# A change to a kernel

A Trainium2 kernel in raw Bass. Each change is traced through the code before it is run; then its result is given, and at the end why.

## The inputs

From the reference program:

~~~python
D_MODEL = 1024
BATCH = 1
SEQ = 1024
DEPTH = 2
HEAD_DIM = 64
N_MIXERS = 2
A_Q_HEADS = 16
A_KV_HEADS = 4
A_HALF_WINDOW = 128
B_GROUPS = ((128, 1), (512, 4), (2048, 16))
B_Q_HEADS = 8
B_KV_HEADS = 2
D_FF = -(-8 * D_MODEL // (3 * 256)) * 256
A_QKV = (A_Q_HEADS + 2 * A_KV_HEADS) * HEAD_DIM
B_QKV = len(B_GROUPS) * (B_Q_HEADS + 2 * B_KV_HEADS) * HEAD_DIM
A_OUT = A_Q_HEADS * HEAD_DIM
B_OUT = B_Q_HEADS * HEAD_DIM
N_A_LAYERS = (DEPTH + 1) // 2
N_B_LAYERS = DEPTH // 2
RMS_EPS = 1e-6
NEG = -1e30
DEPTH_2 = 1
MIX_WIDTH = D_MODEL
SSM_WIDTH = MIX_WIDTH // 2
CONV_WIDTH = MIX_WIDTH - SSM_WIDTH
SSM_GROUP = 16
SSM_N_GROUPS = SSM_WIDTH // SSM_GROUP
SSM_STATE = 64
CONV_HEAD_DIM = 64
CONV_N_HEADS = CONV_WIDTH // CONV_HEAD_DIM
CONV_K = 3
DT_MIN = 0.001
DT_MAX = 0.1
EPS = 1e-6
IN_COLS = 2 * SSM_WIDTH + 4 * CONV_WIDTH
_drawn_inputs = setup_inputs
def setup_inputs(seed=0):
    out = dict(first_inputs(seed))
    for name, value in second_inputs(seed + 1).items():
        if name != "x":
            out[name + "_2"] = value
    return out
def setup_inputs(seed=0):
    import zlib
    import numpy as np
    out = dict(_drawn_inputs(seed))
    spreads = {}
    factors = {'norm_mix': 4.277,
     'a_sink': 62.376,
     'norm_gain_2': 3.372,
     'ssm_a_re_2': 64.0,
     'ssm_a_im_2': 49.672,
     'ssm_log_dt_2': 51.712,
     'ssm_b_re_2': 64.0,
     'ssm_b_im_2': 64.0,
     'ssm_c_re_2': 64.0,
     'ssm_c_im_2': 64.0,
     'ssm_d_2': 3.426,
     'b_glu_2': 200.0,
     'final_norm_gain_2': 23.882}
    for name, (base, spread) in spreads.items():
        noise = np.random.default_rng([zlib.crc32(name.encode()), seed]).standard_normal(out[name].shape)
        drawn = base * np.exp(spread * noise) if base else spread * noise
        out[name] = jnp.asarray(drawn.astype(out[name].dtype))
    for name, factor in factors.items():
        out[name] = (out[name] * factor).astype(out[name].dtype)
    return out
~~~

## The kernel

This version passes the check below. Parts that the changes do not touch are left out, as marked.

~~~python
from contextlib import ExitStack
import concourse.bass as bass
import numpy as np
from concourse import mybir
F32 = mybir.dt.float32
F32R = mybir.dt.float32r
ALU = mybir.AluOpType
ACT = mybir.ActivationFunctionType
P = 128
D = 1024
S = 1024
KC = D // P
ST = S // P
HALF = 512
DH = 64
# ... lines 16 to 21 left out
SW = 512
NG, GC, NS = 32, 16, 64
NP = NG // 2
TB = 8
# ... lines 26 to 28 left out
class Unit:
    def __init__(self, layer, head, group, dil, chunks, first, pad, slope):
        self.layer, self.head, self.group, self.dil = layer, head, group, dil
        self.chunks = chunks
        self.first = first
        self.pad = pad
        self.vtiles = ST + (1 if pad else 0)
        self.slope = slope
    def window(self, n):
# ... lines 38 to 42 left out
        lo = max(0, -(start + self.first))
        hi = min(w, length - start - self.first)
        return lo, hi
    def parts(self, n):
        lo, hi = self.window(n)
        shift = 0 if self.pad else self.first // P
        return [(c, n + c + shift) for c in range(self.chunks) if c * P < hi and (c + 1) * P > lo]
class Ledger:
    def __init__(self):
        self.used, self.freed, self.of = [0] * 4, [0] * 4, {}
    def add(self, name, d, frees=1):
# ... lines 54 to 56 left out
    def block(self, name, counts, frees):
        self.of[name] = (list(self.used), list(self.freed))
        self.used = [a + b for a, b in zip(self.used, counts)]
        self.freed = [a + b for a, b in zip(self.freed, frees)]
class Stream:
    def __init__(self):
        self.last, self.dmas, self.of = [None] * 3, [0] * 3, {}
    def add(self, name, s, last, dmas=1):
# ... lines 65 to 75 stand in the diff
    return 0 if g == 0 else 4 + 12 * (g - 1)
def down_at(g):
    return 8 + 12 * g if g < NF - 1 else 4 + 12 * (NF - 1)
def is_up(pos):
    return pos in (2, 3) or pos >= 4 and (pos - 4) % 12 in (2, 3) and pos < down_at(NF - 1)
def freed_at(pos):
    return sum(1 for p in range(pos % 3, pos, 3) if not is_up(p))
# ... lines 83 to 92 left out
def plan_accumulators():
# ... lines 94 to 97 left out
    def norm(n):
        use.add(("norm sum", n), 3)
        use.add(("norm spread", n), 2, frees=0)
# ... lines 101 to 105 left out
        for what in ("q0", "q1", "kv", "v"):
# ... lines 107 to 114 left out
    ffn = [len(range(d, 12 * NF, 3)) for d in range(3)]
# ... lines 116 to 119 left out
        for what in ("q0", "q1", "kv", "v"):
# ... lines 121 to 137 left out
    for what in ("win", "lag", "z", "u", "u^T"):
# ... lines 139 to 143 left out
    for what in ("y", "y^T", "glu"):
# ... lines 145 to 152 left out
def plan_weights():
    s = Stream()
    def mix(us):
        for u in us:
# ... lines 157 to 168 stand in the diff
    for j in range(4):
        s.add(("conv", j, 0), 0, ("conv", j, 1), 2)
        s.add(("conv", j, 1), 1, ("conv", j, 3), 2)
    rest = [(("z", n), ("z", 2 * n + 1)) for n in range(2)] + [(("u", n), ("u", 3)) for n in range(2)]
    rest += [(("glu",), ("glu", 3))] + [(("out", n), ("out", 2 * n + 1)) for n in range(4)]
    for n, (what, last) in enumerate(rest):
        s.add(what, (2 + n) % 3, last)
    return s.of
def two_blocks_kernel(nc, x, c, ada_w, ada_b, norm_mix, norm_ffn, ffn_w_in, ffn_w_out, a_w_in, a_w_out, a_sink,
# ... lines 178 to 180 left out
    UNITS = units()
    ACC, WTS = plan_accumulators(), plan_weights()
    ctx = ExitStack()
    with ctx:
        def sb(name, shape, dt=F32):
            return ctx.enter_context(nc.sbuf_tensor(name, shape, dt))
        def sem(name):
            return ctx.enter_context(nc.semaphore(name))
        with ExitStack() as parts:
# ... lines 190 to 195 stand in the diff
            part("gate_place", [P, 2, S])
# ... lines 197 to 206 stand in the diff
        cond = sb("cond", [P, KC])
        mod = sb("mod", [P, 2, 48])
        gain = sb("gain", [P, NORMS, KC])
        var = sb("var", [P, NORMS, ST])
        dev = sb("dev", [P, NORMS, ST])
# ... lines 212 to 219 left out
        psum = ctx.enter_context(nc.psum_tensor("psum", [P, 4096], F32))
        acc = [psum[:, 1024 * d:1024 * d + 1024] for d in range(4)]
        ADA_B, COND, GAINS, B_GLU, CONV_W = 0, 96, 104, 160, 164
        def places(*sizes):
            at, got = 0, []
# ... lines 225 to 229 left out
        LAY = []
        for layer, (n_out, width, keys, vals) in enumerate(((8, 384, S, 8), (12, 256, S + P, 9))):
            o_, q_, k_, vt_, v_, s_, p_, b_, d_, e_ = places(
                n_out * S, 4 * S, 2 * keys, keys, 2 * vals * DH, 8 * width, 8 * width, 8 * width, width, 0 if layer == 0 else P)
            LAY.append(dict(
# ... lines 235 to 237 left out
                bias=b_.rearrange("p (b h w) -> p b h w", b=2, h=4), dist=d_, dist16=e_))
        a_end = 8192 + 4096 + 2048 + 1024 + 1024 + 3 * 3072 + 384
        ada_acc = arena[:, a_end:a_end + 1024]
        rows_in = arena[:, 20000:20256].rearrange("p (t f) -> p t f", t=2)
        ada_start = arena[:, 0:16384].rearrange("p (b k n) -> p b k n", b=4, k=KC)
        low_, _, gate_, _, hlow_, ada_sum, ada_ = places(4096, 4096, 2048, 6144, 8192, 1024, 2048)
# ... lines 244 to 249 stand in the diff
        loglen = arena[:, 12480:12672].rearrange("p (u n h) -> p u n h", u=6, n=ST)
        lseT = arena[0:8, 12672:15744].rearrange("p (g t) -> p g t", g=3)
        top = arena[0:8, 15744:16768]
        esum = arena[0:8, 16768:17792]
        mix_tmp = arena[:, 17792:17792 + 4096].rearrange("p (b t) -> p b t", b=4)
# ... lines 255 to 290 left out
        w_landed = [sem(f"w_landed{s}") for s in range(3)]
        acc_ready = [sem(f"acc_ready{d}") for d in range(4)]
        acc_free = [sem(f"acc_free{d}") for d in range(4)]
# ... lines 294 to 300 left out
        dev_ready = sem("dev_ready")
        rstd_ready = sem("rstd_ready")
# ... lines 303 to 308 stand in the diff
        scores_ready = sem("scores_ready")
        scores_read = sem("scores_read")
# ... lines 311 to 327 left out
        shifted = sem("shifted")
        w_high_ready = [sem(f"w_high_ready{s}") for s in range(3)]
        w_split = [sem(f"w_split{s}") for s in range(3)]
# ... lines 331 to 344 left out
        block = ctx.enter_context(nc.Block())
# ... lines 346 to 353 left out
        def mix_columns(u):
            a = UNITS[u]
            if a.layer == 0:
                return 256 * a.head, 1024 + DH * a.head, 1280 + DH * a.head
            g = 2 * a.group + a.head
            return 256 * g, 1536 + DH * g, 1920 + DH * g
        def acc_number(name):
            if name[0] == "ffn":
# ... lines 362 to 367 stand in the diff
            return ACC[("v", u)][2] + 1
        def by_dilation(ap, dil):
# ... lines 370 to 373 left out
        def _(sp):
            def into(name):
                s, last, _ = WTS[name]
                if last:
                    d, number = acc_number(last)
                    sp.wait_ge(acc_ready[d], number)
                return wpair[s], w_landed[s]
            def load(name, rows, k):
                w, landed = into(name)
                sp.dma_start(w[:, :].rearrange("p (k n) -> p k n", k=k), rows).then_inc(landed, 16)
            def load_mix(u):
                cq, ck, cv = mix_columns(u)
                rows = mix_rows[UNITS[u].layer]
                load(("q", u), rows[:, :, cq:cq + 256], KC)
                w, landed = into(("kv", u))
                kv = w[:, 0:1024].rearrange("p (k n) -> p k n", k=KC)
                sp.dma_start(kv[:, :, 0:DH], rows[:, :, ck:ck + DH]).then_inc(landed, 16)
                sp.dma_start(kv[:, :, DH:P], rows[:, :, cv:cv + DH]).then_inc(landed, 16)
            def load_ffn(l):
# ... lines 393 to 400 stand in the diff
                    sp.dma_start(wpair[s][:, :].rearrange("p (k n) -> p k n", k=k), src).then_inc(w_landed[s], 16)
                for s in range(2):
                    d, number = acc_number(lasts[s])
                    sp.wait_ge(acc_ready[d], number)
                    group(0, s)
                sp.wait_ge(acc_ready[1], used[1] + 1)
                with sp.Fori(0, NF // 2) as i:
                    for b in range(2):
                        sp.wait_ge(acc_ready[2], 8 * i + (used[2] + 4 * b - 2))
                        group(2 * i + (b + 1), 0)
                        sp.wait_ge(hid_ready, hid_before + 4 * i + (2 * b + 2))
# ... lines 412 to 419 stand in the diff
            at = 0
            for ap in (norm_mix[0:1], norm_ffn[0:1], norm_mix[1:2], norm_ffn[1:2]):
                sp.dma_start(rows_in[at:at + 8, 1, :], ap.rearrange("o (m f) -> (o m) f", f=P)).then_inc(small_landed, 16)
                at += 8
            for ap in (final_norm, norm_gain_2[0], final_norm_gain_2):
                sp.dma_start(rows_in[at:at + 8, 1, :], ap.rearrange("(m f) -> m f", f=P)).then_inc(small_landed, 16)
                at += 8
            sp.dma_start(rows_in[56:60, 1, :], b_glu_2[0].rearrange("(m f) -> m f", f=P)).then_inc(small_landed, 16)
            sp.dma_start(rows_in[60:72, 1, :], conv_w_2[0].rearrange("k (m f) -> (k m) f", f=P)).then_inc(small_landed, 16)
            sp.dma_start(sink[:, :], a_sink.to_broadcast([P, 16])).then_inc(small_landed, 16)
            for u in range(4):
                load_mix(u)
            sp.wait_ge(ada_read, 20)
# ... lines 433 to 440 stand in the diff
            for j in range(4):
                for h, (first, second) in enumerate(((2, 4), (3, 5))):
                    w, landed = into(("conv", j, h))
                    two = w[:, :].rearrange("p (o k n) -> p o k n", o=2, k=KC)
                    for o, part in enumerate((first, second)):
                        at = SW * part + P * j
                        sp.dma_start(two[:, o], in2_rows[:, :, at:at + P]).then_inc(landed, 16)
# ... lines 448 to 459 left out
        def _(pool):
# ... lines 461 to 498 left out
                    nc.gpsimd.tensor_scalar(lay["bias"][:, u % 2, h, 0:w], src[:, 0:w], -a.slope[h], None, ALU.mult).then_inc(bias_ready, 1)
# ... lines 500 to 650 left out
        def _(pe):
            def take(name):
                d, number, freed = ACC[name]
                if freed:
                    pe.wait_ge(acc_free[d], freed)
                return acc[d], acc_ready[d]
            def weights(name):
                s, _, landed = WTS[name]
                pe.wait_ge(w_landed[s], landed)
                return wpair[s]
            def dense(dst, chunks, w, src, first=True, last=True):
                for n, k in enumerate(chunks):
                    for t in range(2):
# ... lines 664 to 669 stand in the diff
                for t in range(ST):
                    mm = nc.tensor.matmul(dst[:, t:t + 1], hT[:, 0, P * t:P * t + P], ones[:, :], start=True, stop=True)
                mm.then_inc(ready, 1)
                dst, ready = take(("norm spread", n))
                pe.wait_ge(rstd_ready, n + 1)
                for t in range(ST):
                    mm = nc.tensor.matmul(dst[:, P * t:P * t + P], rst[:, n, 4, t:t + 1].to_broadcast([P, P]), ident[:, :], start=True, stop=True)
                mm.then_inc(ready, 1)
# ... lines 678 to 681 left out
            def modulation_sums(dst, parts):
                for m in range(KC):
                    mm = nc.tensor.matmul(dst[:, m:m + 1], parts[:, P * m:P * m + P], ones[:, :], start=True, stop=True)
# ... lines 685 to 712 stand in the diff
                if n == 0:
                    pe.wait_ge(acc_free[0], ACC[("q1", u)][2] + 1)
                    pe.wait_ge(k_ready, 2 * (u + 1))
                lo, hi = a.window(n)
                key = P * n + a.first + a.pad
                for h in range(4):
# ... lines 719 to 721 left out
                    rows = slice(DH * (h % 2), DH * (h % 2) + DH)
                    nc.tensor.matmul(acc[1][:, HALF * (e % 2) + lo:HALF * (e % 2) + hi], lay["q"][rows, u % 2, h // 2, P * n:P * n + P],
                                     lay["k"][rows, u % 2, key + lo:key + hi], start=True, stop=True).then_inc(scores_ready, 1)
            def turn(t):
                u, n = t // 8, t % 8
                lay = LAY[UNITS[u].layer]
# ... lines 728 to 735 left out
            def outputs(t):
                u, n = t // 8, t % 8
                lay = LAY[UNITS[u].layer]
                parts = UNITS[u].parts(n)
                if n == 0:
                    d, _, _ = ACC[("v", u)]
                    pe.wait_ge(acc_free[d], v_free(u))
# ... lines 743 to 745 left out
                for m, (_, vt) in enumerate(parts):
                    mm = nc.tensor.matmul(psum[0:DH, 3584:4096], lay["v"][:, u % 2, vt, :], lay["pt"][:, t % 2, HALF * m:HALF * m + HALF],
                                          start=m == 0, stop=m == len(parts) - 1)
                mm.then_inc(o_ready, 1)
# ... lines 750 to 755 stand in the diff
                    if t - 2 >= 8 * first:
                        outputs(t - 2)
                    if t // 8 + 1 < last:
# ... lines 759 to 764 stand in the diff
                used, freed = ACC[("ffn", l)]
                def at(pos, i):
# ... lines 767 to 797 stand in the diff
                        dst, ready = at(pos + m, i)
                        cols = slice(P * m, P * m + P)
                        split_products(dst, range(2), lambda k: high[:, k, cols], lambda k: low[:, k, cols], lambda k: hid_high[:, b, k, :],
                                       lambda k: hid_low[:, b, k, :]).then_inc(ready, 1)
                gate_up(0, 0, 0, lambda k: pe.wait_ge(h_ready, KC * (2 * l + 1) + k + 1))
                pe.wait_ge(hid_ready, 2 * NF * l + 2)
# ... lines 804 to 977 left out
        def _(act):
            def ready(name):
                d, number = ACC[name][:2]
                act.wait_ge(acc_ready[d], number)
                return acc[d]
            def copied(name):
                d, _, freed = ACC[name]
                act.wait_ge(acc_free[d], freed + 1)
            def copy(dst, name, src=None, scale=1.0):
                a = ready(name)
                nc.scalar.activation(dst, a if src is None else src(a), ACT.Copy, scale=scale).then_inc(acc_free[ACC[name][0]], 1)
            def norm(n, wait_chunk):
                for k in range(KC):
                    wait_chunk(k)
# ... lines 992 to 1007 stand in the diff
                copy(in_sequence(q[:, u % 2, m, :], a.dil), (f"q{m}", u), lambda s: by_dilation(s, a.dil), 1 / 8)
            def exponentials(t):
                u, n = t // 8, t % 8
                a, lay = UNITS[u], LAY[UNITS[u].layer]
                ti = t if a.layer == 0 else t - 32
                lo, hi = a.window(n)
# ... lines 1014 to 1021 left out
            def turned_copy(t):
                u, n = t // 8, t % 8
                cols = HALF * len(UNITS[u].parts(n))
                act.wait_ge(pt_ready, t + 1)
                if t >= 2:
                    act.wait_ge(o_ready, t - 1)
                nc.scalar.activation(LAY[UNITS[u].layer]["pt"][:, t % 2, 0:cols], psum[:, 2048:2048 + cols], ACT.Copy).then_inc(pt_read, 1)
# ... lines 1029 to 1042 stand in the diff
                def weights_high(s, g):
                    act.wait_ge(w_landed[s], 16 * g + 16 * (landed[s] + 1))
                    nc.scalar.activation(w_high[:, s], wpair[s][:, :], ACT.Copy).then_inc(w_high_ready[s], 1)
                def gates(pos, b, i, first=False):
                    for m in range(2):
                        at = pos + m
                        d = at % 3
                        if not first:
                            act.wait_ge(hid_ready, 4 * i + (2 * b + 2 * NF * l + m + 1))
                        act.wait_ge(acc_ready[d], 8 * i + (used[d] + at // 3 + 1))
                        nc.scalar.activation(gate_act[:, m, :], acc[d], ACT.Silu).then_inc(acc_free[d], 1)
                def hidden_high(b, g):
                    for m in range(2):
                        act.wait_ge(hid_ready, 2 * g + (2 * NF * l + m + 1))
                        nc.scalar.activation(hid_high[:, b, m, :], hid[:, b, m, :], ACT.Copy).then_inc(hid_high_ready, 1)
# ... lines 1058 to 1065 stand in the diff
                gates(0, 0, 0, True)
                weights_high(0, 1)
                hidden_high(0, 0)
                weights_high(1, 1)
                with act.Fori(0, NF // 2 - 1) as i:
                    for b in range(2):
# ... lines 1072 to 1078 stand in the diff
                act.wait_ge(acc_ready[d], number)
                for s in range(2):
                    act.wait_ge(w_landed[s], 16 * (landed[s] + 1))
                    nc.scalar.activation(w_high[:, s], wpair[s][:, :], ACT.Copy).then_inc(w_high_ready[s], 1)
            def ffn_done(l, k):
                used, freed = ACC[("ffn", l)]
                pos = down_at(NF - 1) + k
                act.wait_ge(acc_free[pos % 3], freed[pos % 3] + freed_at(pos) + 1)
# ... lines 1087 to 1098 left out
            nc.scalar.activation(loglen[:, :, :, :].rearrange("p u n h -> p (u n h)"), stat_l[:, :, :].rearrange("p t h -> p (t h)"), ACT.Ln).then_inc(log_ready, 1)
            act.wait_ge(log_diff, 3)
            nc.scalar.activation(lseT, lseT, ACT.Exp).then_inc(share_exp, 1)
# ... lines 1102 to 1112 stand in the diff
                copy(conv_y, ("conv", j, 0))
                copied(("conv", j, 1))
                nc.scalar.activation(conv_y, conv_v[:, 0:S], ACT.Copy, scale=vec[:, CONV_W + j:CONV_W + j + 1]).then_inc(conv_tap, 1)
                copied(("conv", j, 2))
                nc.scalar.activation(conv_v[:, 2:2 + S], ready(("conv", j, 3)), ACT.Silu).then_inc(acc_free[3], 1)
            for e in range(4):
                nc.scalar.activation(zs[:, e, :], ready(("z", e)), ACT.Silu).then_inc(acc_free[e], 1)
# ... lines 1120 to 1124 left out
            for d in range(4):
                src = ready(("y", d)).rearrange("p (g j h) -> p j g h", g=8, j=TB)
# ... lines 1127 to 1138 left out
        def _(dve):
# ... lines 1140 to 1144 left out
            def ready(name):
                d, number = ACC[name][:2]
                dve.wait_ge(acc_ready[d], number)
                return acc[d]
            def copied(name):
                d, _, freed = ACC[name]
# ... lines 1151 to 1163 left out
            def modulation(r):
                name = ("ada", r)
                nc.vector.tensor_tensor(mod[:, 0, 8 * r:8 * r + 8], ready(name)[:, 0:8], vec[:, 8 * r:8 * r + 8], ALU.add).then_inc(free(name), 1)
            def sum_squares(n, k):
                if k > 0:
                    dve.wait_ge(squares, KC * n + k + 1)
                    if (KC - 1) * n + k > 1:
                        dve.wait_ge(squares_summed, (KC - 1) * n + k - 1)
                    nc.vector.tensor_tensor(hT[:, 0, :], hT[:, 0, :], hT[:, k, :], ALU.add).then_inc(squares_summed, 1)
            def norm(n):
# ... lines 1174 to 1179 stand in the diff
                a = ready(("norm sum", n))
                nc.vector.tensor_scalar(var[:, n, :], a[:, 0:ST], 1.0 / D, EPS, ALU.mult, ALU.add).then_inc(acc_free[3], 1)
                dve.wait_ge(dev_ready, n + 1)
# ... lines 1183 to 1188 left out
            def normalise(n):
                g = vec[:, GAINS + 8 * n:GAINS + 8 * n + 8]
                if n < 4:
                    l, at = n // 2, 24 * (n % 2) + 8
                    after(nc.vector.scalar_tensor_tensor(gain[:, n, :], mod[:, l, at:at + 8], 1.0, g, ALU.add, ALU.mult))
                else:
# ... lines 1195 to 1213 stand in the diff
                for half in range(2):
                    dst = lay["k"][DH * half:DH * half + DH, u % 2, a.pad:a.pad + S]
                    nc.vector.tensor_copy(in_sequence(dst, a.dil), by_dilation(src[0:DH], a.dil)).then_inc(k_ready, 1)
                nc.vector.tensor_copy(in_sequence(lay["vT"][0:DH, a.pad:a.pad + S], a.dil), by_dilation(src[DH:P], a.dil)).then_inc(acc_free[0], 1)
# ... lines 1218 to 1220 left out
            def biased(t):
                u, n = t // 8, t % 8
                a, lay = UNITS[u], LAY[UNITS[u].layer]
                ti = t if a.layer == 0 else t - 32
                lo, hi = a.window(n)
# ... lines 1226 to 1234 left out
                for h in range(4):
                    e = 4 * t + h
                    at = S + HALF * (e % 2)
# ... lines 1238 to 1247 left out
            def normalised(t):
                u, n = t // 8, t % 8
                a, lay = UNITS[u], LAY[UNITS[u].layer]
                ti = t if a.layer == 0 else t - 32
                lo, hi = a.window(n)
# ... lines 1253 to 1262 left out
            def outputs(t):
                u, n = t // 8, t % 8
                a, lay = UNITS[u], LAY[UNITS[u].layer]
                m = 4 * a.group + 2 * a.head if a.layer == 1 else 2 * a.head
                dve.wait_ge(o_ready, t + 1)
                src = psum[0:DH, 3584:4096].rearrange("p (m r q) -> p m r q", m=2, r=2)
                for half in range(2):
                    dst, rows = lay["oT"][DH * half:DH * half + DH, m:m + 2, :], src[:, :, half, :]
# ... lines 1271 to 1274 left out
                    else:
                        dst = dst.rearrange("p m (a r) -> p m r a", r=16)[:, :, 2 * n:2 * n + 2, :]
                        rows = rows.rearrange("p m (r a) -> p m r a", r=2)
# ... lines 1278 to 1290 stand in the diff
                    if 8 * first <= t - 1 < 8 * last:
# ... lines 1292 to 1297 stand in the diff
            def add_product(name, k, g):
                a = ready(name)
                ins = nc.vector.scalar_tensor_tensor(xT[:, k, :], a, g, xT[:, k, :], ALU.mult, ALU.add)
# ... lines 1301 to 1306 left out
                        nc.vector.tensor_scalar(ada_sum, ada_ffn[:, 0], cond[:, 0:1], None, ALU.mult).then_inc(ada_read, 1)
                    else:
                        nc.vector.scalar_tensor_tensor(ada_sum, ada_ffn[:, k % 2], cond[:, k:k + 1], ada_sum, ALU.mult, ALU.add).then_inc(ada_read, 1)
# ... lines 1310 to 1316 stand in the diff
                    for m in range(2):
                        gate, up = pos + m, pos + 2 + m
                        dve.wait_ge(acc_free[gate % 3], TURN[gate % 3] * i + (freed[gate % 3] + freed_at(gate) + 1))
                        dve.wait_ge(acc_ready[up % 3], 8 * i + (used[up % 3] + up // 3 + 1))
                        nc.vector.tensor_tensor(hid[:, b, m, :], gate_act[:, m, :], acc[up % 3], ALU.mult).then_inc(hid_ready, 1)
                    for m in range(2):
                        dve.wait_ge(hid_high_ready, 2 * g + (2 * NF * l + m + 1))
                        v = hid[:, b, m, :]
                        nc.vector.tensor_tensor(hid_low[:, b, m, :], v, as_f32(hid_high[:, b, m, :]), ALU.subtract).then_inc(hid_split, 1)
                def down(pos, i, last=False):
                    for k in range(KC):
                        d, number = (pos + k) % 3, (pos + k) // 3
# ... lines 1329 to 1332 left out
                def modulation_sums(i):
                    dve.wait_ge(acc_ready[3], i + (used[3] + 1))
                    at = 8 * i + 8
                    nc.vector.tensor_tensor(mod[:, 1, bass.ds(at, 8)], acc[3][:, 0:8], vec[:, bass.ds(8 * i + 56, 8)], ALU.add).then_inc(acc_free[3], 1)
                def half(b, i, last=False):
                    weights_low(2, 2 * i + b)
                    if l == 0:
                        next_modulation(range(4 * b, 4 * b + 4), i)
# ... lines 1341 to 1348 stand in the diff
                hidden(0, 0, 0, 0)
                weights_low(0, 1)
                weights_low(1, 1)
                with dve.Fori(0, NF // 2 - 1) as i:
                    for b in range(2):
# ... lines 1354 to 1364 stand in the diff
            for k in range(0, KC, 2):
                copy(xT[:, k, :], ("x", k))
# ... lines 1367 to 1411 left out
            for m in range(4):
                for g in range(3):
                    name = ("alpha", m, g)
                    nc.vector.tensor_tensor(mix_tmp[:, g], LAY[1]["oT"][:, 4 * g + m, :], ready(name), ALU.mult).then_inc(free(name), 1)
                copied(("alpha", m, 2))
# ... lines 1417 to 1432 stand in the diff
                    at = CONV_W + 4 * k + j
                    return vec[:, at:at + 1]
                copied(("conv", j, 0))
                nc.vector.tensor_tensor(conv_v[:, 2:2 + S], conv_y, ready(("conv", j, 1)), ALU.mult).then_inc(acc_free[1], 1)
# ... lines 1437 to 1439 left out
                nc.vector.tensor_tensor(conv_y, conv_y, ready(("conv", j, 2)), ALU.mult).then_inc(acc_free[2], 1)
# ... lines 1441 to 1532 left out
~~~

## The check

Each version is built for the chip and then run in the instruction-level simulator with its race detector on. The run must end, and the outputs must be finite and agree with the reference within bounds. A version can fail by a data race, a semaphore race, a deadlock, NaN or inf, wrong values, a read of memory that it has not written, or a refusal by the build. The simulator fills memory that was never written with NaN and refuses most reads of bytes that still belong to an earlier tile.

## Change 1, to the kernel above

~~~diff
--- before.py
+++ after.py
@@ -65,11 +65,12 @@
         self.dmas[s] += dmas
         self.of[name] = (s, self.last[s], 16 * self.dmas[s])
         self.last[s] = last
-    def block(self, name, n, lasts):
+    def block(self, name, counts, lasts):
         self.of[name] = (list(self.last), list(self.dmas))
         self.last = list(lasts)
-        self.dmas = [a + n for a in self.dmas]
+        self.dmas = [a + n for a, n in zip(self.dmas, counts)]
 NF = FF // 256
+LOADS = (NF + 1, NF, NF - 1)
 NORMS = 7
 SSM_LOADS = 19
 def gate_up_at(g):
@@ -157,12 +158,14 @@
             s.add(("q", u), 0, ("q1", u))
             s.add(("kv", u), 1, ("kv", u), 2)
     def ffn(l):
-        s.block(("ffn", l), NF, [("ffn", l, gate_up_at(NF - 1) + 1), ("ffn", l, gate_up_at(NF - 1) + 3), ("ffn", l, down_at(NF - 1) + 7)])
+        lasts = (down_at(NF - 1) + KC - 1, gate_up_at(NF - 1) + 3, down_at(NF - 2) + KC - 1)
+        s.block(("ffn", l), LOADS, [("ffn", l, pos) for pos in lasts])
     mix(range(4))
     for n in range(4):
         s.add(("wo", 0, n), (2 + n) % 3, ("wo", 0, 2 * n + 1))
     ffn(0)
     mix(range(4, 10))
+    s.last[2] = ("kv", 9)
     for n in range(2):
         s.add(("wo", 1, n), (2 + n) % 3, ("wo", 1, 4 * n + 3))
     ffn(1)
@@ -190,6 +193,7 @@
             def part(name, shape):
                 return parts.enter_context(nc.sbuf_tensor(name, shape, F32R))
             hT_high = part("hT_high", [P, KC, S])
+            h_low_mix = part("h_low_mix", [P, KC, S])
             w_low = [part(f"w_low{s}", [P, 2048]) for s in range(3)]
             hid_low = part("hid_low", [P, 2, 2, S])
             hid_high = part("hid_high", [P, 2, 2, S])
@@ -197,10 +201,10 @@
             w_high = part("w_high", [P, 3, 2048])
             h_low = part("h_low", [P, KC, S])
         hT = sb("hT", [P, KC, S])
+        xT = sb("xT", [P, KC, S])
         wpair = [sb(f"wpair{s}", [P, 2048]) for s in range(3)]
         arena_words = 27900
         arena = sb("arena", [P, arena_words])
-        xT = sb("xT", [P, KC, S])
         ident = sb("ident", [P, P])
         ones = sb("ones", [P, 1])
         vec = sb("vec", [P, 176])
@@ -244,6 +248,8 @@
         hid = low_.rearrange("p (b m t) -> p b m t", b=2, m=2)
         gate_act = gate_.rearrange("p (m t) -> p m t", m=2)
         h_whole = hlow_.rearrange("p (k t) -> p k t", k=KC)
+        h_whole_mix = arena[:, 0:8192].rearrange("p (k t) -> p k t", k=KC)
+        x_kept = out[0].rearrange("(p a) d -> p a d", p=P)
         ada_ffn = ada_.rearrange("p (b n) -> p b n", b=2)
         ada_mid = wpair[2][:, :].rearrange("p (k n) -> p k n", k=KC)
         lse = arena[:, 12288:12480].rearrange("p (g n h) -> p g n h", g=3, n=ST)
@@ -303,6 +309,10 @@
         scaled = sem("scaled")
         h_ready = sem("h_ready")
         x_ready = sem("x_ready")
+        mix_high = sem("mix_high")
+        mix_split = sem("mix_split")
+        x_stored = sem("x_stored")
+        x_back = sem("x_back")
         k_ready = sem("k_ready")
         pad_ready = sem("pad_ready")
         bias_ready = sem("bias_ready")
@@ -362,6 +372,10 @@
                 used, _ = ACC[name[:2]]
                 return name[2] % 3, used[name[2] % 3] + name[2] // 3 + 1
             return ACC[name][:2]
+        def mix_weights(what, u):
+            if what == "q":
+                return wpair[0][:, :], w_low[2][:, :], w_low[0][:, :], 2 * (u - 4) + 1
+            return wpair[1][:, 0:1024], w_low[1][:, 1024:2048], w_low[1][:, 0:1024], 2 * (u - 4) + 2
         def as_f32(ap):
             return ap.bitcast(F32)
         def v_free(u):
@@ -393,8 +407,8 @@
                 lasts, _ = WTS[("ffn", l)]
                 used, _ = ACC[("ffn", l)]
                 hid_before = 2 * NF * l
-                def group(g, s):
-                    if s == 2:
+                def group(g, s, rows=False):
+                    if s == 2 or rows:
                         src, k = wout_rows[l][:, bass.ds(2 * g, 2), :], 2
                     else:
                         src, k = win_rows[l][:, :, bass.ds(256 * g + s * FF, 256)], KC
@@ -412,8 +426,9 @@
                         group(2 * i + (b + 1), 1)
                         sp.wait_ge(acc_ready[0], used[0] + 8 * i + (2 + 4 * b))
                         group(2 * i + b, 2)
-                sp.wait_ge(acc_ready[0], used[0] + 4 * (NF - 1) + 2)
-                group(NF - 1, 2)
+                d, number = acc_number(("ffn", l, gate_up_at(NF - 1) + 1))
+                sp.wait_ge(acc_ready[d], number)
+                group(NF - 1, 0, True)
             for n, (ap, r) in enumerate(((ada_b.rearrange("l (m f) -> (l m) f", f=P), 96), (c.rearrange("o (m f) -> (o m) f", f=P), 8))):
                 sp.dma_start(rows_in[96 * n:96 * n + r, 0, :], ap).then_inc(cond_landed, 16)
             sp.dma_start(hT[:, :, :], x[0].rearrange("(t p) d -> p t d", p=P)).then_inc(x_landed, 16)
@@ -433,8 +448,18 @@
             for n in range(4):
                 load(("wo", 0, n), wo_rows[0][:, :, 256 * n:256 * n + 256], KC)
             load_ffn(0)
-            for u in range(4, 10):
+            load_mix(4)
+            used, freed = ACC[("ffn", 0)]
+            for k in range(KC):
+                pos = down_at(NF - 1) + k
+                sp.wait_ge(acc_free[pos % 3], freed[pos % 3] + freed_at(pos) + 1)
+                sp.dma_start(x_kept[:, k, :], xT[:, k, :]).then_inc(x_stored, 16)
+            for u in range(5, 10):
                 load_mix(u)
+            d, number = acc_number(("kv", 9))
+            sp.wait_ge(acc_ready[d], number)
+            sp.wait_ge(x_stored, 16 * KC)
+            sp.dma_start(xT[:, :, :], x_kept).then_inc(x_back, 16)
             for n in range(2):
                 load(("wo", 1, n), wo_rows[1][:, :, 512 * n:512 * n + 512], 4)
             load_ffn(1)
@@ -664,6 +689,17 @@
                         mm = nc.tensor.matmul(dst[:, HALF * t:HALF * t + HALF], w(k), src(k)[:, HALF * t:HALF * t + HALF],
                                               start=first and n == 0, stop=last and n == len(chunks) - 1)
                 return mm
+            def split_products(dst, chunks, high, low, src_high, src_low, wait=None, first=True, last=True):
+                for n, k in enumerate(chunks):
+                    if wait:
+                        wait(k)
+                    for w, srcs in ((high, (src_high, src_low)), (low, (src_high,))):
+                        for m, src in enumerate(srcs):
+                            for t in range(2):
+                                mm = nc.tensor.matmul(dst[:, HALF * t:HALF * t + HALF], w(k), src(k)[:, HALF * t:HALF * t + HALF],
+                                                      start=first and n == 0 and w is high and m == 0,
+                                                      stop=last and n == len(chunks) - 1 and w is low)
+                return mm
             def norm(n):
                 dst, ready = take(("norm sum", n))
                 pe.wait_ge(squares_summed, (KC - 1) * (n + 1))
@@ -685,28 +721,40 @@
                 return mm
             def project(u, part):
                 lay = LAY[UNITS[u].layer]
-                if part < 6:
-                    name = (("q0", "q1", "kv")[part // 2], u)
-                    if part % 2 == 0:
+                starts = (0, 4, 8, 11, 14, 17, 20, 24, 24)
+                for what in range(3):
+                    lo, hi = max(starts[part], KC * what) - KC * what, min(starts[part + 1], KC * what + KC) - KC * what
+                    if lo >= hi:
+                        continue
+                    name = (("q0", "q1", "kv")[what], u)
+                    if lo == 0:
                         take(name)
                     d = ACC[name][0]
-                    w = weights(("kv" if part >= 4 else "q", u))[:, :]
-                    w = w[:, 0:1024].rearrange("p (k n) -> p k n", k=KC) if part >= 4 else w.rearrange("p (k n) -> p k n", k=KC)
-                    at = P * (part // 2) if part < 4 else 0
-                    first = part % 2 == 0
+                    first, last, chunks = lo == 0, hi == KC, range(lo, hi)
                     if u in (0, 4):
-                        pe.wait_ge(h_ready, KC * (2 * UNITS[u].layer) + 4 * (part % 2) + 4)
-                    mm = dense(acc[d], range(4 * (part % 2), 4 * (part % 2) + 4), lambda k: w[:, k, at:at + P], lambda k: hT[:, k, :],
-                               first, not first)
-                    if not first:
+                        pe.wait_ge(h_ready, KC * 2 * UNITS[u].layer + hi)
+                    at = P * what if what < 2 else 0
+                    if u >= 4:
+                        _, high, low, number = mix_weights("kv" if what == 2 else "q", u)
+                        pe.wait_ge(mix_split, number)
+                        high, low = (v.rearrange("p (k n) -> p k n", k=KC) for v in (high, low))
+                        cols = slice(at, at + P)
+                        mm = split_products(acc[d], chunks, lambda k: high[:, k, cols], lambda k: low[:, k, cols], lambda k: hT_high[:, k, :],
+                                            lambda k: h_low_mix[:, k, :], None, first, last)
+                    else:
+                        w = weights(("kv" if what == 2 else "q", u))[:, :]
+                        w = (w[:, 0:1024] if what == 2 else w).rearrange("p (k n) -> p k n", k=KC)
+                        mm = dense(acc[d], chunks, lambda k: w[:, k, at:at + P], lambda k: hT[:, k, :], first, last)
+                    if last:
                         mm.then_inc(acc_ready[d], 1)
-                if part == 7:
-                    dst, ready = take(("v", u))
-                    if u == 4:
-                        pe.wait_ge(pad_ready, 2)
-                    for n in range(UNITS[u].vtiles):
-                        mm = nc.tensor.transpose(dst[:, DH * n:DH * n + DH], lay["vT"][0:DH, P * n:P * n + P], ident[0:DH, 0:DH])
-                    mm.then_inc(ready, 1)
+            def turn_values(u):
+                lay = LAY[UNITS[u].layer]
+                dst, ready = take(("v", u))
+                if u == 4:
+                    pe.wait_ge(pad_ready, 2)
+                for n in range(UNITS[u].vtiles):
+                    mm = nc.tensor.transpose(dst[:, DH * n:DH * n + DH], lay["vT"][0:DH, P * n:P * n + P], ident[0:DH, 0:DH])
+                mm.then_inc(ready, 1)
             def scores(t):
                 u, n = t // 8, t % 8
                 a, lay = UNITS[u], LAY[UNITS[u].layer]
@@ -750,6 +798,7 @@
             def attention(first, last):
                 for part in range(8):
                     project(first, part)
+                turn_values(first)
                 for t in range(8 * first, 8 * last + 2):
                     if t < 8 * last:
                         scores(t)
@@ -759,6 +808,8 @@
                         project(t // 8 + 1, t % 8)
                     if 8 * first <= t - 1 < 8 * last:
                         turn(t - 1)
+                    if t % 8 == 7 and t // 8 + 1 < last:
+                        turn_values(t // 8 + 1)
                     if t % 8 == 7 and t < 32:
                         modulation(2 + t // 8, 4 + 4 * (t // 8 + 1))
             def ffn(l):
@@ -767,31 +818,22 @@
                     d = pos % 3
                     pe.wait_ge(acc_free[d], TURN[d] * i + (freed[d] + freed_at(pos)))
                     return acc[d], acc_ready[d]
-                def split_products(dst, chunks, high, low, src_high, src_low, wait=None):
-                    for n, k in enumerate(chunks):
-                        if wait:
-                            wait(k)
-                        for w, srcs in ((high, (src_high, src_low)), (low, (src_high,))):
-                            for m, src in enumerate(srcs):
-                                for t in range(2):
-                                    mm = nc.tensor.matmul(dst[:, HALF * t:HALF * t + HALF], w(k), src(k)[:, HALF * t:HALF * t + HALF],
-                                                          start=n == 0 and w is high and m == 0, stop=k == chunks[-1] and w is low)
-                    return mm
                 def gate_up(pos, g, i, wait=None):
                     for n, (s, m) in enumerate(((0, 0), (0, 1), (1, 0), (1, 1))):
                         dst, ready = at(pos + n, i)
                         if m == 0:
-                            pe.wait_ge(w_split[s], g + (NF * l + 1))
+                            pe.wait_ge(w_split[s], g + (LOADS[s] * l + 1))
                         low = w_low[s][:, :].rearrange("p (k n) -> p k n", k=KC)
                         high = w_high[:, s].rearrange("p (k n) -> p k n", k=KC)
                         cols = slice(P * m, P * m + P)
                         split_products(dst, range(KC), lambda k: high[:, k, cols], lambda k: low[:, k, cols], lambda k: hT_high[:, k, :],
                                        lambda k: h_low[:, k, :], wait if n == 0 else None).then_inc(ready, 1)
                 def down(pos, g, b, i, last=False):
-                    pe.wait_ge(w_split[2], g + (NF * l + 1))
+                    s = 0 if last else 2
+                    pe.wait_ge(w_split[s], LOADS[0] * (l + 1) if last else g + (LOADS[2] * l + 1))
                     pe.wait_ge(hid_split, 2 * g + (2 * NF * l + 2))
-                    low = w_low[2][:, :].rearrange("p (k n) -> p k n", k=2)
-                    high = w_high[:, 2].rearrange("p (k n) -> p k n", k=2)
+                    low = w_low[s][:, :].rearrange("p (k n) -> p k n", k=2)
+                    high = w_high[:, s].rearrange("p (k n) -> p k n", k=2)
                     for m in range(KC):
                         if not last and m in (0, 1):
                             pe.wait_ge(hid_ready, 2 * g + (2 * NF * l + 3 + m))
@@ -992,16 +1034,25 @@
                     nc.scalar.activation(hT[:, k, :], xT[:, k, :], ACT.Square).then_inc(squares, 1)
                 if n in (1, 3):
                     first_weights(n // 2)
+                if n == 2:
+                    projection_high("q", 4)
+                    projection_high("kv", 4)
                 act.wait_ge(acc_free[3], ACC[("norm sum", n)][2] + 1)
                 nc.scalar.activation(dev[:, n, :], var[:, n, :], ACT.Sqrt).then_inc(dev_ready, 1)
                 if n < 4:
                     l, at = n // 2, 24 * (n % 2)
                     for k in range(KC):
                         act.wait_ge(scaled, KC * n + k + 1)
-                        if n % 2:
-                            nc.scalar.activation(hT_high[:, k, :], h_whole[:, k, :], ACT.Identity, bias=mod[:, l, at + k:at + k + 1]).then_inc(shifted, 1)
+                        if n > 0:
+                            whole = h_whole_mix if n == 2 else h_whole
+                            nc.scalar.activation(hT_high[:, k, :], whole[:, k, :], ACT.Identity, bias=mod[:, l, at + k:at + k + 1]).then_inc(shifted, 1)
                             continue
                         nc.scalar.activation(hT[:, k, :], hT[:, k, :], ACT.Identity, bias=mod[:, l, at + k:at + k + 1]).then_inc(h_ready, 1)
+            def projection_high(what, u):
+                s, _, landed = WTS[(what, u)]
+                whole, high, _, _ = mix_weights(what, u)
+                act.wait_ge(w_landed[s], landed)
+                nc.scalar.activation(high, whole, ACT.Copy).then_inc(mix_high, 1)
             def queries(u, m):
                 a = UNITS[u]
                 q = LAY[a.layer]["q"]
@@ -1029,14 +1080,20 @@
             def attention(first, last):
                 queries(first, 0)
                 queries(first, 1)
+                if first == 4:
+                    projection_high("q", 5)
                 for t in range(8 * first, 8 * last + 1):
                     u, n = t // 8, t % 8
-                    if u + 1 < last and n in (2, 4):
-                        queries(u + 1, n // 2 - 1)
+                    if u + 1 < last and n in (2, 5):
+                        queries(u + 1, n // 3)
                     if t < 8 * last:
                         exponentials(t)
                     if t > 8 * first:
                         turned_copy(t - 1)
+                    if u >= 4 and n == 1 and u + 1 < last:
+                        projection_high("kv", u + 1)
+                    if u >= 4 and n == 6 and u + 2 < last:
+                        projection_high("q", u + 2)
             def ffn(l):
                 used, freed = ACC[("ffn", l)]
                 _, landed = WTS[("ffn", l)]
@@ -1058,8 +1115,7 @@
                 def half(b, i, last=False):
                     weights_high(2, 2 * i + b)
                     gates(4 + 12 * b, b, i)
-                    if not last:
-                        weights_high(0, 2 * i + (b + 2))
+                    weights_high(0, NF if last else 2 * i + (b + 2))
                     hidden_high(1 - b, 2 * i + (b + 1))
                     if not last:
                         weights_high(1, 2 * i + (b + 2))
@@ -1072,7 +1128,6 @@
                         half(b, i)
                 half(0, NF // 2 - 1)
                 half(1, NF // 2 - 1, True)
-                weights_high(2, NF - 1)
             def first_weights(l):
                 _, landed = WTS[("ffn", l)]
                 d, number = acc_number(("wo", l, KC - 1))
@@ -1102,11 +1157,11 @@
             norm(3, lambda k: copied(("wo", 1, k)))
             ffn(1)
             norm(4, lambda k: ffn_done(1, k))
+            norm(5, lambda k: act.wait_ge(x_ready, k + 1))
             act.wait_ge(ssm_landed, 16 * SSM_LOADS)
             nc.scalar.activation(dt, ldt, ACT.Exp).then_inc(ssm_exp, 1)
             act.wait_ge(ssm_power, 1)
             nc.scalar.activation(mag, st2, ACT.Exp).then_inc(ssm_exp, 1)
-            norm(5, lambda k: act.wait_ge(x_ready, k + 1))
             for j in range(4):
                 if j:
                     act.wait_ge(conv_ready, j)
@@ -1174,6 +1229,9 @@
                 deviations(n)
                 if n in (1, 3):
                     first_weights(n // 2)
+                if n == 2:
+                    projection_low("q", 4)
+                    projection_low("kv", 4)
                 normalise(n)
             def deviations(n):
                 sum_squares(n, KC - 1)
@@ -1195,19 +1253,26 @@
                     after(nc.vector.tensor_copy(gain[:, n, :], g))
                 spread = ready(("norm spread", n))
                 def low(k):
-                    dve.wait_ge(shifted, KC * (n // 2) + k + 1)
-                    v, shift = h_whole[:, k, :], mod[:, n // 2, 24 + k:25 + k]
-                    nc.vector.scalar_tensor_tensor(h_low[:, k, :], v, shift, as_f32(hT_high[:, k, :]), ALU.add, ALU.subtract).then_inc(h_ready, 1)
+                    dve.wait_ge(shifted, KC * (n - 1) + k + 1)
+                    if n == 2:
+                        dve.wait_ge(x_stored, 16 * KC)
+                    at = 24 * (n % 2) + k
+                    v, shift = (h_whole_mix if n == 2 else h_whole)[:, k, :], mod[:, n // 2, at:at + 1]
+                    nc.vector.scalar_tensor_tensor((h_low_mix if n == 2 else h_low)[:, k, :], v, shift, as_f32(hT_high[:, k, :]), ALU.add, ALU.subtract).then_inc(h_ready, 1)
                 for k in range(KC):
-                    dst = xT if n == 4 else h_whole if n in (1, 3) else hT
+                    dst = xT if n == 4 else h_whole if n in (1, 3) else h_whole_mix if n == 2 else hT
                     done = scaled if n < 4 else x_ready if n == 4 else h_ready
                     nc.vector.scalar_tensor_tensor(dst[:, k, :], xT[:, k, :], gain[:, n, k:k + 1], spread, ALU.mult, ALU.mult).then_inc(done, 1)
                     if n == 4:
                         sum_squares(5, k - 1)
-                    if n in (1, 3) and k > 0:
+                    if n in (1, 2, 3) and k > 0:
                         low(k - 1)
-                if n in (1, 3):
+                if n in (1, 2, 3):
                     low(KC - 1)
+            def projection_low(what, u):
+                whole, high, low, number = mix_weights(what, u)
+                dve.wait_ge(mix_high, number)
+                nc.vector.tensor_tensor(low, whole, as_f32(high), ALU.subtract).then_inc(mix_split, 1)
             def keys_values(u):
                 a, lay = UNITS[u], LAY[UNITS[u].layer]
                 src = ready(("kv", u))
@@ -1278,13 +1343,15 @@
                     nc.vector.tensor_copy(dst, rows).then_inc(o_read, 1)
             def attention(first, last):
                 keys_values(first)
+                if first == 4:
+                    projection_low("q", 5)
                 for t in range(8 * first, 8 * last + 2):
                     u, n = t // 8, t % 8
                     if n == 0 and u < last:
                         values(u)
                         if 0 < u < 4:
                             modulation(1 + u)
-                    if n == 6 and u + 1 < last:
+                    if n == 7 and u + 1 < last:
                         keys_values(u + 1)
                     if t < 8 * last:
                         biased(t)
@@ -1292,6 +1359,10 @@
                         normalised(t - 1)
                     if t - 2 >= 8 * first:
                         outputs(t - 2)
+                    if u >= 4 and n == 1 and u + 1 < last:
+                        projection_low("kv", u + 1)
+                    if u >= 4 and n == 6 and u + 2 < last:
+                        projection_low("q", u + 2)
                     if t < 32 and n % 2 == 0:
                         m = 4 * u + n // 2
                         piece(ada_mid, ada_acc[:, 128 * n:128 * n + 256], ada_landed[4], 16 * (m + 1), 7 * (4 + m), 4 + m)
@@ -1310,7 +1381,7 @@
             def ffn(l):
                 used, freed = ACC[("ffn", l)]
                 def weights_low(s, g):
-                    dve.wait_ge(w_high_ready[s], g + (NF * l + 1))
+                    dve.wait_ge(w_high_ready[s], g + (LOADS[s] * l + 1))
                     w = wpair[s][:, :]
                     nc.vector.tensor_tensor(w_low[s][:, :], w, as_f32(w_high[:, s]), ALU.subtract).then_inc(w_split[s], 1)
                 def hidden(pos, b, i, g):
@@ -1341,8 +1412,7 @@
                     hidden(4 + 12 * b, 1 - b, i, 2 * i + (b + 1))
                     if l == 0 and b == 1:
                         modulation_sums(i)
-                    if not last:
-                        weights_low(0, 2 * i + (b + 2))
+                    weights_low(0, NF if last else 2 * i + (b + 2))
                     down(8 + 12 * b, i)
                     if not last:
                         weights_low(1, 2 * i + (b + 2))
@@ -1354,11 +1424,10 @@
                         half(b, i)
                 half(0, NF // 2 - 1)
                 half(1, NF // 2 - 1, True)
-                weights_low(2, NF - 1)
                 down(down_at(NF - 1), 0, True)
             def first_weights(l):
                 for s in range(2):
-                    dve.wait_ge(w_high_ready[s], NF * l + 1)
+                    dve.wait_ge(w_high_ready[s], LOADS[s] * l + 1)
                     w = wpair[s][:, :]
                     nc.vector.tensor_tensor(w_low[s][:, :], w, as_f32(w_high[:, s]), ALU.subtract).then_inc(w_split[s], 1)
             copy(vec[:, 0:104], ("vectors", 0), lambda s: s[:, 0:104])
@@ -1417,16 +1486,17 @@
                 after(nc.vector.tensor_tensor(mix_tmp[:, 3], mix_tmp[:, 0], mix_tmp[:, 1], ALU.add))
                 nc.vector.tensor_tensor(LAY[1]["oT"][:, m, :], mix_tmp[:, 3], mix_tmp[:, 2], ALU.add).then_inc(mixed, 1)
                 dve.wait_ge(mixed, m + 1)
+            dve.wait_ge(x_back, 16)
             for k in range(KC):
                 add_product(("wo", 1, k), k, mod[:, 1, 16 + k:17 + k])
                 sum_squares(3, k - 1)
             norm(3)
             ffn(1)
             norm(4)
+            dve.wait_ge(x_ready, KC)
+            norm(5)
             dve.wait_ge(den_ready, 1)
             nc.vector.reciprocal(inv, den).then_inc(inv_ready, 1)
-            dve.wait_ge(x_ready, KC)
-            norm(5)
             after(nc.vector.memset(conv_v[:, 0:2], 0.0))
             for j in range(4):
                 def tap(k):
~~~

### Trace

1. Hunks in diff order.
   - `Stream.block` takes per-slot counts; `LOADS = (NF + 1, NF, NF - 1)`; the last ffn weights move from slot 2 to slot 0; `s.last[2] = ("kv", 9)`.
   - New part `h_low_mix`; `xT` moves to follow `hT`; `h_whole_mix`, `x_kept`, four semaphores and `mix_weights` are added.
   - SP: `group(NF - 1, 0, True)`, a store of `xT` to `out`, and a reload.
   - PE: `split_products` is hoisted; `project` is split by `starts`; `turn_values` is separated; `down` uses slot 0 at the end.
   - ACT: `projection_high`; norm 2 writes `hT_high`; `queries` moves from n in (2, 4) to (2, 5); norm 5 moves.
   - DVE: `projection_low`; norm 2's `low`; `keys_values` moves from n == 6 to n == 7; slot counts change; a wait on `x_back` is added.

2. Slot counts. FF is 2816, so NF = 11 and LOADS = (12, 11, 10). SP's `Fori(0, NF // 2)` runs 5 trips of 2. Slot 0 gets group 0, groups 1..10 and the final rows, 12 in all. Slot 1 gets 11 and slot 2 gets groups 0..9, so 10. ACT calls `weights_high(0, g)` for g = 0, 1, 2..10 and, at `last`, 11. `16 * g + 16 * (landed[s] + 1)` with g = 11 is the twelfth load. PE's final `down` waits `LOADS[0] * (l + 1)` = 12, then 24. These agree.

3. Can the extra slot-0 load overwrite weights still being read? SP first waits for `("ffn", l, gate_up_at(NF - 1) + 1)`, position 4 + 108 + 1 = 113, the second gate product, which is the last reader of slot 0 before it. `weights_high(0, NF)` waits for that load, so `w_high[:, 0]` is free as well. Closed.

4. Overlay. `places(4096, 4096, 2048, 6144, 8192, ...)` matches `hid_low`, `hid_high`, `gate_place`, `w_high`, `h_low` at the head of the arena. Thus `hT_high` lies on `hT`, `w_low` on `wpair`, and `h_low_mix` now on the moved `xT`. Both are 8192 words, so the later offsets still line up. `h_low_mix` destroys `xT`, hence the store. `low(k)` waits `x_stored` at 16 * KC before it writes, and `shifted` shows that the scaling read of that `xT` chunk has finished. The reload waits for kv 9, the last reader of `h_low_mix`, and for the stores; DVE waits `x_back` before adding. Closed on these lines.

5. Split weights in layer B. The high half of q goes to `w_low[2]`, the low half in place to `w_low[0]`. ACT writes the high half after the q load has landed, and that load waited for `("q1", u - 1)`. The increments run q4=1, kv4=2, q5=3, kv5=4, q6=5, kv6=6, the same order on ACT and DVE and the same as `mix_weights`. The wo load into slot 2 waits for kv 9. Closed.

6. Which accumulator do the projections use? `keys_values` ends with `.then_inc(acc_free[0], 1)`, so kv is in acc[0]. `scores` waits `acc_free[0], ACC[("q1", u)][2] + 1`, so q1 is in acc[0] too. Scores occupy acc[1], turned tiles start at 2048 and outputs are at 3584. The third field of ACC is the freed count before that use: `copied` waits for it plus one. So `take(("kv", u))`, which waits `acc_free[d]` at `freed`, needs q1's copy, done by ACT's `queries(u, 1)`. The body of `Ledger.add` is left out, but these uses fix its meaning.

7. `starts = (0, 4, 8, 11, 14, 17, 20, 24, 24)` by hand. Part 0 is q0 chunks 0..3 and part 1 is q0 4..7. Part 2 is q1 0..2 and part 3 is q1 3..5. Part 4 covers 14..17: for `what` = 1, lo = 6 and hi = 8, which finishes q1; for `what` = 2, lo = max(14, 16) - 16 = 0 and hi = 1, so kv begins in the same part. There `if lo == 0: take(name)` makes PE wait for q1's copy in the middle of part 4.

8. Does the copy come without further work from PE? Take layer A, u = 0, projecting unit 1. PE at t = 4 issues `scores(4)`, `outputs(2)`, `project(1, 4)`, and only then `turn(3)`. ACT at t = 4 has n = 4, which is no longer in `(2, 5)`, so it runs `exponentials(4)` and `turned_copy(3)`. The latter waits `act.wait_ge(pt_ready, t + 1)`, that is 4, the completion of `turn(3)`. `queries(1, 1)` follows only at t = 5, with `n // 3` = 1.

9. The cycle: PE stands in `project(1, 4)` at `take(("kv", 1))` until ACT runs `queries(1, 1)`; ACT stands in `turned_copy(3)` until PE runs `turn(3)`, which is behind `project(1, 4)` on PE's stream. Could another increment meet PE's wait? `acc_free[0]` next rises through q1's copy itself; `keys_values(1)` needs kv first. Could `pt_ready` reach 4 earlier? Each engine takes its own stream in program order (the Trainium skill's architecture page gives each engine one instruction stream and program counter), and turns 0 to 2 are the only earlier ones. Neither wait can be met.

10. The code before the change, for contrast: q1 ended in part 3 and ACT copied it at the start of n = 4, after `turned_copy(2)`, which needed only `turn(2)` from PE's t = 3. `take` in part 4 was therefore satisfiable. The same test on q0 in the new code: q0 ends in part 1, and ACT copies it at n = 2 after `turned_copy(0)`, fed by `turn(0)` at PE's t = 1, so part 2 proceeds. The prologue's `project(first, part)` is also met, since ACT runs both `queries(first, ...)` before its loop. Only part 4 inside the loop closes a ring.

11. Remaining places. DVE's `keys_values(u + 1)` at n == 7 needs kv from part 6 at PE's t = 6; `turn_values` comes after `turn(t - 1)` at t = 7, which DVE can feed. Norm 5 ahead of the `ssm_exp` work changes issue order only; the deciding lines around `den_ready` are left out.

12. Forecast: the reuse of `xT` and the split counts hold as printed. The ring between `take(("kv", 1))` on PE and `turned_copy(3)` on ACT does not depend on timing and is met in the first layer's attention at t = 4, before any layer-B change matters. The run should stop there with engines waiting for each other.

Verdict before the run: it deadlocks (chance of passing: 4 in 100).

### Result

The version deadlocked.

~~~text
DeadlockException: Deadlock detected!
simulate(): machine quiescent with 9 timeline(s) still parked — deadlock:
  Core 0: PE waits for ACT, ACT waits for PE.
  The program has branches, so an instruction said to be still to come may never run.
  Core 0: PE is stuck at I-1354 (EventSemaphore, just before kernel.py:689): acc_free0 (Sem112) is 8 and must be >= 9. ACT I-7920 (Activation, kernel.py:1030) would add 1, but comes 2 instructions after I-7917, where ACT is stuck; 97 more instructions would add to it.
  Core 0: ACT is stuck at I-7917 (EventSemaphore, just before kernel.py:1079): pt_ready (Sem145) is 3 and must be >= 4. PE I-1370 (Matmult, kernel.py:781) would add 1, but comes 15 instructions after I-1354, where PE is stuck; 76 more instructions would add to it.
  Core 0: SP is stuck at I-76 (DMACopy, kernel.py:404): acc_ready0 (Sem108) is 9 and must be >= 10. PE I-1426 (Matmult, kernel.py:689) would add 1, but comes 58 instructions after I-1354, where PE is stuck; 90 more instructions would add to it.
  Core 0: DVE is stuck at I-9460 (EventSemaphore, just before kernel.py:1305): pt_ready (Sem145) is 3 and must be >= 4. PE I-1370 (Matmult, kernel.py:781) would add 1, but comes 15 instructions after I-1354, where PE is stuck; 76 more instructions would add to it.
  Core 0: PL is stuck at I-414 (TensorScalarPtr, kernel.py:524): scores_read
~~~

## Trying a fix

Step 9 names this ring: `acc_free0` at 8 of 9 stops PE at kv's `take`; `pt_ready` at 3 of 4 stops ACT and, by its own line, DVE. The entry 17 starts kv in part 4; 16 defers it to part 5, after `turn(3)`. PL's line is cut.

~~~diff
--- before.py
+++ after.py
@@ -722,5 +722,5 @@
             def project(u, part):
                 lay = LAY[UNITS[u].layer]
-                starts = (0, 4, 8, 11, 14, 17, 20, 24, 24)
+                starts = (0, 4, 8, 11, 14, 16, 20, 24, 24)
                 for what in range(3):
                     lo, hi = max(starts[part], KC * what) - KC * what, min(starts[part + 1], KC * what + KC) - KC * what
~~~

Part 4 now ends q1 with chunks 6 and 7, so `turn(3)` follows without a wait for q1's copy. ACT then runs `queries` at n = 5 before `turned_copy(4)`, which meets the `take` of part 5. Parts 5 and 6 do four kv chunks each, so `keys_values` at n = 7 still finds kv done. The main risk is a later fault that the early stop hid: the reuse of `xT`, the layer-B weights, or norm 5 against left-out lines. Chance of passing: 77 in 100.

The patched version passed the check.

The pass bears out the one-entry repair: it cures the ring in both layers, since `project` serves each, and adds no wait. The `xT` reuse, the layer-B split and the moved norm 5, which the try named as risks, passed together, none tested alone, and the patched version was not run on a chip. The patch gives up the change's division of chunks: part 4 does two instead of three, part 5 four.

## Why change 1 failed

The rule, from the code and the message, is that an engine cannot reach a later increment while an earlier wait on its own stream is unmet. Before the change, ACT copied q1 at n = 4, ahead of `turned_copy(3)`, which protected these lines. The change moved that copy to n = 5 and left kv's `take` in part 4, where it already stood.

A chip would hang too: the code's waits are unsatisfiable, which the Trainium skill's page on debugging hangs lists as a cause.

The trace in hindsight. Steps 7 to 9 decided it. Step 2 is inexact in one detail: `weights_high(0, g)` is never called with g = 0, since ACT's `first_weights` makes that first copy itself; the count of 12 stands. Step 5 is false in part: "that load waited for `("q1", u - 1)`" does not hold for u = 4. Slot 0's `last` is then `("ffn", 0, 131)`, since `down_at(10)` is 124 and KC - 1 is 7. This leaves the step's conclusion standing.

Step 6 inferred q1's and kv's accumulator and the meaning of the third ACC field, because most of `plan_accumulators` and the `Ledger.add` body are left out; the message agrees with both. Step 11 left the lines around `den_ready` open; the patched version's pass shows that the check does not object there, nor to the `xT` reuse in step 4.

To carry over. When work is regrouped into parts interleaved with a loop on another engine, or a release in that loop moves to a later trip, check for each part that first takes an accumulator in which trip the other engine frees it, and that nothing ahead of that release waits for an instruction the first engine issues after that take.
